# A change to a kernel

A Trainium2 kernel in raw Bass. Each change is traced through the code before it is run; then its result is given, and at the end why.

## The inputs

From the reference program:

~~~python
D_MODEL = 1024
BATCH = 1
SEQ = 512
DEPTH = 2
DEC_BATCH = 8
DEC_SEQ = 8
PAST_LEN = 4096
PAGE_SIZE = 128
N_MIXERS = 2
N_HGRN_LAYERS = (DEPTH + 1) // 2
N_S5_LAYERS = DEPTH // 2
HGRN_HEAD_DIM = 128
HGRN_HEADS = D_MODEL // HGRN_HEAD_DIM
HGRN_CHUNK = 32
S5_GROUP_CH = 16
S5_GROUPS = D_MODEL // S5_GROUP_CH
S5_STATE = 64
S5_DT_MIN = 1e-3
S5_DT_MAX = 1e-1
D_FF = 2816
MACARON_SCALE = 0.5
EPS = 1e-6
GATE_FLOOR = 1e-30
kernel_name = "hgrn2_s5_macaron_hybrid_step"
_drawn_inputs = setup_inputs
def setup_inputs(seed: int = 0) -> dict:
    key = jax.random.key(seed)
    ks = iter(jax.random.split(key, 32))
    f32 = jnp.float32
    def nrm(shape, scale):
        return jax.random.normal(next(ks), shape, f32) * scale
    def gain(shape):
        return 1.0 + nrm(shape, 0.02)
    D, F = D_MODEL, D_FF
    G, GC, P = S5_GROUPS, S5_GROUP_CH, S5_STATE
    H, K = HGRN_HEADS, HGRN_HEAD_DIM
    NA, NB = N_HGRN_LAYERS, N_S5_LAYERS
    return {
        "x_prompt": nrm((BATCH, SEQ, D), 1.0),
        "x_sample": nrm((DEC_BATCH, DEC_SEQ, D), 1.0),
        "state_hgrn": nrm((NA, DEC_BATCH, H, K, K), 0.3),
        "state_s5_re": nrm((NB, DEC_BATCH, G, P), 0.1),
        "state_s5_im": nrm((NB, DEC_BATCH, G, P), 0.1),
        "ln_ffn1": gain((DEPTH, D)),
        "ffn1_w_in": nrm((DEPTH, D, 2 * F), D ** -0.5),
        "ffn1_w_out": nrm((DEPTH, F, D), F ** -0.5),
        "ln_mix": gain((DEPTH, D)),
        "ln_ffn2": gain((DEPTH, D)),
        "ffn2_w_in": nrm((DEPTH, D, 2 * F), D ** -0.5),
        "ffn2_w_out": nrm((DEPTH, F, D), F ** -0.5),
        "hgrn_lb_logits": nrm((DEPTH, D), 0.1),
        "hgrn_w_in": nrm((NA, D, 4 * D), D ** -0.5),
        "hgrn_gnorm": gain((NA, K)),
        "hgrn_w_out": nrm((NA, D, D), D ** -0.5),
        "s5_a_re": -0.5 + nrm((NB, G, P), 0.01),
        "s5_a_im": jnp.pi * jnp.arange(P, dtype=f32) + nrm((NB, G, P), 0.01),
        "s5_log_dt": jax.random.uniform(next(ks), (NB, G), f32, math.log(S5_DT_MIN), math.log(S5_DT_MAX)),
        "s5_b_re": nrm((NB, G, P, GC), (2 * GC) ** -0.5),
        "s5_b_im": nrm((NB, G, P, GC), (2 * GC) ** -0.5),
        "s5_c_re": nrm((NB, G, GC, P), (2 * P) ** -0.5),
        "s5_c_im": nrm((NB, G, GC, P), (2 * P) ** -0.5),
        "s5_d": nrm((NB, D), 1.0),
        "s5_w_glu": nrm((NB, D, 2 * D), D ** -0.5),
        "ln_final": gain((D,)),
    }
def setup_inputs(seed=0):
    import zlib
    import numpy as np
    out = dict(_drawn_inputs(seed))
    spreads = {}
    factors = {'ln_ffn1': 3.681,
     'ln_ffn2': 5.747,
     'hgrn_gnorm': 15.982,
     's5_a_re': 16.727,
     's5_c_re': 24.504,
     's5_c_im': 24.648,
     'ln_final': 7.822}
    for name, (base, spread) in spreads.items():
        noise = np.random.default_rng([zlib.crc32(name.encode()), seed]).standard_normal(out[name].shape)
        drawn = base * np.exp(spread * noise) if base else spread * noise
        out[name] = __import__('jax').numpy.asarray(drawn.astype(out[name].dtype))
    for name, factor in factors.items():
        out[name] = (out[name] * factor).astype(out[name].dtype)
    return out
~~~

## The kernel

This version passes the check below. Parts that the changes do not touch are left out, as marked.

~~~python
from contextlib import ExitStack
import concourse.bass as bass
from concourse import mybir
F32 = mybir.dt.float32
F32R = mybir.dt.float32r
I32 = mybir.dt.int32
U8 = mybir.dt.uint8
ALU = mybir.AluOpType
ACT = mybir.ActivationFunctionType
D_MODEL = 1024
SEQ = 512
DEC_BATCH = 8
DEC_SEQ = 8
D_FF = 2816
HEADS = 8
GROUPS = 64
GROUP_CH = 16
STATE = 64
EPS = 1e-6
GATE_FLOOR = 1e-30
P = 128
SAMPLE = DEC_BATCH * DEC_SEQ
T = SEQ + SAMPLE
HALF = T // 2
BANK = 512
NK = D_MODEL // P
CHUNKS = SEQ // P
F_GROUPS = (12, 10)
HALVINGS = (1, 2, 4, 8, 16, 32, 64)
LEVELS = 1 + len(HALVINGS)
SAMPLE_LEVELS = 4
LIFT = 8
BLOCKS = T // LIFT
PROMPT_BLOCKS = SEQ // LIFT
ST = GROUPS // 2
SUPER = 8
STEPS = PROMPT_BLOCKS // SUPER
ST_CT = ST // NK
# ... lines 39 to 43 left out
        self.kind, self.name, self.pairs, self.kt, self.cols = kind, name, pairs, kt, cols
# ... lines 45 to 52 left out
    at = {"pair": 0, "tile": 0}
# ... lines 54 to 68 left out
        self.eng, self.sem, self.base, self.n = eng, sem, 0, 0
# ... lines 70 to 74 left out
        done, self.base, self.n = self.n, self.base + self.n, 0
        return done
def build_trunk(nc, x_prompt, x_sample, state_hgrn, state_s5_re, state_s5_im, ln_ffn1, ffn1_w_in, ffn1_w_out,
# ... lines 78 to 80 left out
    PH, END = phases()
    place = {"at": nc.sbuf_base + (-nc.sbuf_base) % 64}
    limit = nc.sbuf_usable_end
    def sb(name, shape, dt=F32, at=None):
        size = 1 if dt == U8 else 4
        for n in shape[1:]:
            size *= n
        size += -size % 32
        where = place["at"] if at is None else at
        if at is None:
            place["at"] += size
        assert where + size <= limit, (name, where + size, limit)
        return nc.alloc_sbuf_tensor_at(name, shape, dt, offset=where)
    x = sb("x", [P, NK, T])
    h_at = place["at"]
    h_hi = sb("h_hi", [P, NK, T], F32R)
    h_lo = sb("h_lo", [P, NK, T], F32R)
# ... lines 98 to 100 left out
    rstd = sb("rstd", [P, T])
    ssq = sb("ssq", [P, T])
    sq = sb("sq", [P, T])
    ident = sb("ident", [P, P])
    ones = sb("ones", [P, P])
    eps_t = sb("eps_t", [P, 1])
    vec = sb("vec", [P, P])
# ... lines 108 to 135 left out
    c_pow = sb("c_pow", [P, 2, ST_CT, (LIFT + 1) * GROUP_CH])
# ... lines 137 to 140 left out
    kz = sb("kz", [2 * GROUP_CH, ST_CT, (2 * LIFT - 1) * GROUP_CH])
# ... lines 142 to 145 left out
    o_hi = sb("o_hi", [P, NK, T], F32R)
    o_lo = sb("o_lo", [P, NK, T], F32R)
# ... lines 148 to 156 left out
    k_tok = sb("k_tok", [P, CHUNKS + 1, P])
# ... lines 158 to 183 left out
    fs_rows = sb("fs_rows", [P, 2, 2, P], at=e_at)
    assert place["at"] <= limit
# ... lines 186 to 191 stand in the diff
    m_i = [sb(f"m_i{n}", [P, P], I32, at=mask_at + 4 * P * n) for n in range(4)]
    m_f = [sb(f"m_f{n}", [P, P], F32, at=mask_at + 4 * P * (4 + n)) for n in range(4)]
# ... lines 194 to 199 stand in the diff
        return ctx.enter_context(nc.semaphore(name))
    with ctx:
# ... lines 202 to 213 left out
        full = [sem(f"full{s}") for s in range(2)]
        free = [sem(f"free{s}") for s in range(2)]
# ... lines 216 to 220 left out
        ssq_done = sem("ssq_done")
# ... lines 222 to 236 left out
        cpart_done = sem("cpart_done")
        tap_full = sem("tap_full")
# ... lines 239 to 245 stand in the diff
        sc_full = sem("sc_full")
        sc_read = sem("sc_read")
# ... lines 248 to 250 left out
        kt_full = sem("kt_full")
        ktok_done = sem("ktok_done")
# ... lines 253 to 266 left out
        o_ready = sem("o_ready")
# ... lines 268 to 297 left out
        z_ready = sem("z_ready")
# ... lines 299 to 305 stand in the diff
                up_at[p.name] = at
                at += 2 * p.pairs
        COL = {"ln_ffn1": 0, "ln_mix": 16, "ln_ffn2": 32, "ln_final": 48, "lb": 56, "s5_d": 72, "gnorm": 80}
        NVEC = 81
        NORMS = [(COL["ln_ffn1"], 0), (COL["ln_mix"], 1), (COL["ln_ffn2"], 2), (COL["ln_ffn1"] + NK, 3),
                 (COL["ln_mix"] + NK, None), (COL["ln_ffn2"] + NK, 4), (COL["ln_final"], None)]
        MAKES = {("down", ("ffn1_0", 1)): 1, ("hgrn_out", ("hgrn", 0)): 2, ("down", ("ffn2_0", 1)): 3,
# ... lines 313 to 318 stand in the diff
            return flat[:, bass.ds(i * w, n * w)]
# ... lines 320 to 329 left out
        def _(sp):
# ... lines 331 to 358 left out
            def load_pair(ph, i):
                for j in range(2):
                    sp.wait_ge(w_ready[j], i + ph.pair0)
                    sp.wait_ge(begun, 1)
                    dst = w_raw[j][:, 0:ph.size].rearrange("p (a k c) -> p a k c", a=ph.cols, c=P)
                    src = w_source(ph, j, i)
                    if ph.cols == 2:
                        for a in range(2):
                            sp.dma_start(dst[:, a], src[a]).then_inc(w_dma[j], 16)
                    else:
                        for r in range(2):
                            k0, k1 = r * ph.kt // 2, (r + 1) * ph.kt // 2
                            sp.dma_start(dst[:, 0, k0:k1], src[0][:, k0:k1]).then_inc(w_dma[j], 16)
            def load_piece(ct):
# ... lines 373 to 375 left out
                for r, (b_d, c_d) in enumerate(((s5_b_re, s5_c_re), (s5_b_im, s5_c_im))):
                    b_v = b_d[0].rearrange("g p c -> (g p) c").rearrange("(a s q) c -> a q s c", s=ST_CT, q=P)
# ... lines 378 to 380 left out
                        sp.dma_start(c_in[:, r, d], c_v[ct]).then_inc(pin, 16)
# ... lines 382 to 388 stand in the diff
                sp.wait_ge(s_out_done, h + 1)
# ... lines 390 to 395 left out
            for ph in PH:
# ... lines 397 to 416 left out
                elif ph.kind == "glu":
                    load_pair(ph, 0)
                    sp.wait_ge(ssq_done, 5 * NK)
# ... lines 420 to 426 stand in the diff
                        sp.dma_start(wi[ct][:], wi_d[ct]).then_inc(wy_ld[ct], 16)
# ... lines 428 to 430 left out
                    for ct in range(2, NK):
                        sp.wait_ge(y_full, ct - 1)
                        sp.dma_start(wc[ct % 2][:], wc_d[ct]).then_inc(wy_ld[ct % 2], 16)
                        sp.dma_start(wi[ct % 2][:], wi_d[ct]).then_inc(wy_ld[ct % 2], 16)
# ... lines 435 to 438 left out
                    for r, s in enumerate((re_s, im_s)):
                        v = s[0].rearrange("b g p -> b (g p)").rearrange("b (s q) -> (b s) q", q=P)
# ... lines 441 to 446 stand in the diff
                    with sp.Fori(int(ph is PH[0]), ph.pairs) as i:
                        load_pair(ph, i)
                    if ph.kind == "hgrn_out":
# ... lines 450 to 456 stand in the diff
                    sp.dma_start(y_sample.rearrange("b t d -> (b t) d"), y_rows[0:SAMPLE, c, :]).then_inc(y_st, 16)
# ... lines 458 to 463 stand in the diff
        def _(pool):
            nc.gpsimd.memset(ident[:], 0.0).then_inc(begun, 1)
            nc.gpsimd.memset(ones[:], 1.0).then_inc(consts, 1)
            nc.gpsimd.memset(eps_t[:], EPS).then_inc(consts, 1)
# ... lines 468 to 472 left out
            nc.gpsimd.memset(kz[:], 0.0).then_inc(s_st[0], 1)
# ... lines 474 to 481 left out
            def rest(ph, j, i):
                pool.wait_ge(w_hi_done[j], i + (ph.pair0 + 1))
                n = ph.size
                nc.gpsimd.tensor_tensor(w_lo[j][:, 0:n], w_raw[j][:, 0:n], f32(w_hi[j][:, 0:n]), ALU.subtract)\
                    .then_inc(w_ready[j], 1)
# ... lines 487 to 500 left out
            for n, ph in enumerate(PH):
                if ph.kind == "hgrn_in":
# ... lines 503 to 507 left out
                    with pool.Fori(0, HEADS // 2 - 1) as i:
                        rest(ph, 0, i * 2 + 2)
                        rest(ph, 1, i * 2 + 2)
                        states(i * 2 + 1, 1, i)
                        rest(ph, 0, i * 2 + 3)
# ... lines 513 to 520 stand in the diff
                            rest(ph, j, i)
        @block.scalar
        def _(act):
            act.dma_start(x_rows[:, 0:CHUNKS, :], x_prompt[0].rearrange("(c p) d -> p c d", p=P)).then_inc(x_in, 16)
            act.dma_start(x_rows[0:SAMPLE, CHUNKS, :], x_sample.rearrange("b t d -> (b t) d")).then_inc(x_in, 16)
# ... lines 526 to 530 left out
            def split(ph, j, i, prev, i_prev):
                if prev is not None:
                    if i_prev is None:
                        s, n = prev.last_use(j)
                        act.wait_ge(full[s], n)
                    elif prev.kind == "glu":
                        for s in range(2):
                            act.wait_ge(full[s], i_prev * 2 + (prev.tile0 + j + 1))
                    elif prev.cols == 2:
                        act.wait_ge(full[1], i_prev * 2 + (prev.tile0 + j + 1))
                    else:
                        act.wait_ge(full[j], i_prev + (prev.tile0 + 1))
                act.wait_ge(w_dma[j], i * 32 + (ph.pair0 * 32 + 32))
                nc.scalar.activation(w_hi[j][:, 0:ph.size], w_raw[j][:, 0:ph.size], ACT.Copy).then_inc(w_hi_done[j], 1)
# ... lines 545 to 551 stand in the diff
                    split(ph, 0, i + 1, ph, i)
                elif n + 1 < len(PH):
                    split(PH[n + 1], 0, 0, ph, None)
            def norm_tile(r, m, taken):
                gain, fill = NORMS[r]
# ... lines 557 to 563 stand in the diff
            def root(r):
                act.wait_ge(norm_full, r + 1)
                nc.scalar.activation(halves(sq[:]), ps[:, 4:6, 0:HALF], ACT.Sqrt, scale=1.0 / D_MODEL, bias=eps_t[:])\
                    .then_inc(sd_done, 1)
            act.wait_ge(vec_full, 1)
            nc.scalar.activation(vec[:, 0:NVEC], ps[:, 0, 0:NVEC], ACT.Copy).then_inc(vec_done, 1)
            act.wait_ge(vec_done, 1)
# ... lines 571 to 576 stand in the diff
                def unit(i, j, last=False):
# ... lines 578 to 582 left out
                    act.wait_ge(free[0], t + 1)
# ... lines 584 to 595 left out
            def ffn_down(n, ph):
                r = MAKES.get((ph.kind, ph.name))
                pieces = ph.kind == "down" and ph.name[0] == "ffn1_0"
                def unit(i, j, last=False):
                    split_next(n, ph, j, i, last)
                    if pieces:
                        ct = i + ph.name[1] * (NK // 2)
                        if j == 0:
# ... lines 604 to 608 left out
                            nc.scalar.activation(o[STATE:P], v[STATE:P, :, 1], ACT.Copy).then_inc(ct_done, 1)
# ... lines 610 to 618 left out
                        else:
# ... lines 620 to 641 stand in the diff
                    for j in range(2):
                        unit(i, j)
                for j in range(2):
                    unit(ph.pairs - 1, j, last=True)
            def hgrn(n_ph, ph):
                def project_f(n, b):
                    act.wait_ge(free[1], n * 2 + (ph.tile0 + 1))
                    nc.scalar.activation(k_t[b][:], pre[:], ACT.Sigmoid, scale=-1.0).then_inc(sig_done, 1)
                    if not isinstance(n, int) or n:
                        act.wait_ge(qk_done, n * LEVELS - (LEVELS - 2))
                    nc.scalar.activation(f_t[:], pre[:], ACT.Sigmoid).then_inc(sig_done, 1)
                def project_g(n, b):
                    act.wait_ge(free[1], n * 2 + (ph.tile0 + 2))
                    nc.scalar.activation(s_g[b][:], pre[:], ACT.Silu).then_inc(silu_g, 1)
                def take_turned(m, bank_done, dst, done):
                    act.wait_ge(bank_done, m + 1)
                    if not isinstance(m, int) or m:
                        act.wait_ge(o_full, m)
# ... lines 660 to 666 stand in the diff
                    nc.scalar.activation(sq[:, 0:SEQ], ps[:, 5, :], ACT.Square)
                    nc.scalar.activation(sq[:, SEQ:T], ps[:, 4, 0:SAMPLE], ACT.Square).then_inc(osq_done, 1)
                    act.wait_ge(r_full, m + 1)
                    nc.scalar.activation(halves(sq[:]), ps[:, 6:8, 0:HALF], ACT.Sqrt, scale=1.0 / P, bias=eps_t[:])\
                        .then_inc(osd_done, 1)
                def o_high(head):
                    if head is not None:
                        act.wait_ge(og_done, head + 1)
                        act.wait_ge(begun, 1)
                        nc.scalar.activation(cols(o_hi, head), ssq[:], ACT.Copy).then_inc(o_hi_done, 1)
                def step(n, b, m, before, last=False):
                    if n is not None:
                        if isinstance(n, int) and n == 0:
                            split(ph, 1, 0, PH[n_ph - 1], None)
                            root(READS[(ph.kind, ph.name)])
                        else:
                            split(ph, 1, n, ph, n - 1)
                        project_f(n, b)
# ... lines 685 to 697 stand in the diff
                    if m is not None:
                        tail(m)
# ... lines 700 to 708 left out
            def s5(n, ph):
# ... lines 710 to 768 left out
                def unit(i, j, last=False):
                    split_next(n, ph, j, i, last)
                    t = i * 2 + (ph.tile0 + j)
                    act.wait_ge(full[1], t + 1)
                    act.wait_ge(gs_done, i * 2 + j)
                    nc.scalar.activation(halves(t_s[:]), pair(1), ACT.Sigmoid).then_inc(free[1], 1)
# ... lines 775 to 777 left out
                with act.Fori(1, ph.pairs - 1) as i:
                    for j in range(2):
                        unit(i, j)
                for j in range(2):
# ... lines 782 to 792 stand in the diff
            V = nc.vector
            def norm_tile(r, m):
                gain, fill = NORMS[r]
                if fill is not None:
                    dve.wait_ge(h_hi_done, m + (fill * NK + 1))
                    V.scalar_tensor_tensor(out=cols(h_lo, m), in0=cols(x, m), scalar=vec[:, bass.ds(m + gain, 1)],
                                           in1=f32(cols(h_hi, m)), op0=ALU.mult, op1=ALU.subtract).then_inc(h_ready, 1)
                dve.wait_ge(ssq_done, m + r * NK)
                dve.wait_ge(sq_done, m + (r * NK + 1))
                V.tensor_tensor(ssq[:], ssq[:], sq[:], ALU.add).then_inc(ssq_done, 1)
# ... lines 803 to 807 left out
            def reciprocal(r):
                dve.wait_ge(sd_done, r + 1)
                V.reciprocal(rstd[:], sq[:]).then_inc(rstd_done, 1)
                dve.wait_ge(rstd_done, r + 1)
# ... lines 812 to 961 left out
            def b_part(ct):
# ... lines 963 to 968 left out
                for g in range(2):
                    rows = slice(STATE * g, STATE * (g + 1))
# ... lines 971 to 990 left out
            def ffn_up(ph):
# ... lines 992 to 1008 left out
                first = 0
                if ph is PH[0]:
# ... lines 1011 to 1024 left out
                    first = 4
# ... lines 1026 to 1028 left out
            def down(ph):
# ... lines 1030 to 1035 left out
                scale = 1.0 if ph.kind == "hgrn_out" else 0.5
# ... lines 1037 to 1060 left out
            def hgrn(ph):
                reciprocal(1)
                link(V.memset(score[:], 0.0))
                def level(m, b, n):
# ... lines 1065 to 1096 left out
                def take(dst, s, n, k):
                    dve.wait_ge(full[s], n * 2 + (ph.tile0 + k + 1))
                    scaled(dst, s).then_inc(free[s], 1)
                def gates(n, b):
                    dve.wait_ge(sig_done, n * 2 + 2)
# ... lines 1102 to 1108 stand in the diff
                    for c in range(1, CHUNKS):
                        decay = e_t[:, 560 + c:561 + c]
                        out = s_chunk[:, c, :] if c < CHUNKS - 1 else s_end[b][:]
                        if c == CHUNKS - 1:
                            dve.wait_ge(s_st[b], turn * 32 + 1)
                        ins = V.scalar_tensor_tensor(out=out, in0=s_chunk[:, c - 1, :], scalar=decay, in1=kv(c),
                                                     op0=ALU.mult, op1=ALU.add)
# ... lines 1116 to 1121 stand in the diff
                    V.tensor_tensor(sv, sv, ps[:, 6:8, :], ALU.add).then_inc(s_out_done, 1)
                    dve.wait_ge(silu_g, m + 1)
                    dve.wait_ge(o_ready, m)
# ... lines 1125 to 1128 left out
                    V.scalar_tensor_tensor(out=ssq[:, SEQ:T], in0=ps[:, 4, 0:SAMPLE], scalar=gn,
                                           in1=s_g[b][:, SEQ:T], op0=ALU.mult, op1=ALU.mult).then_inc(on_done, 1)
                def invert(head, quarter):
                    if head is not None:
                        dve.wait_ge(osd_done, head + 1)
                        at = slice(quarter * T // 4, (quarter + 1) * T // 4)
                        V.reciprocal(o_rs[:, at], sq[:, at]).then_inc(inv_done, 1)
                def normalise(head):
                    if head is not None:
                        dve.wait_ge(on_done, head + 1)
                        dve.wait_ge(inv_done, head * 4 + 4)
                        V.tensor_tensor(ssq[:], ssq[:], o_rs[:], ALU.mult).then_inc(og_done, 1)
                def o_rest(head):
                    if head is not None:
                        dve.wait_ge(o_hi_done, head + 1)
                        V.tensor_tensor(cols(o_lo, head), ssq[:], f32(cols(o_hi, head)), ALU.subtract).then_inc(o_ready, 1)
                def step(n, b, m, turn, before):
                    links = int(n is not None) + (CHUNKS - 1 if m is not None else 0)
# ... lines 1147 to 1188 stand in the diff
                link.settle()
                step(1, 1, 0, 0, None)
# ... lines 1191 to 1203 left out
            def s5(ph):
# ... lines 1205 to 1246 left out
                before = s5_s[:, :, :, PROMPT_BLOCKS:].rearrange("p r s b -> p r b s")
# ... lines 1248 to 1271 left out
                def unit(i, j):
                    t = i * 2 + (ph.tile0 + j)
                    m = i * 2 + j
                    dve.wait_ge(full[0], t + 1)
                    dve.wait_ge(free[1], t + 1)
                    V.tensor_tensor(halves(t_a[:]), pair(0), halves(t_s[:]), ALU.mult).then_inc(free[0], 1)
                    dve.wait_ge(free[0], t + 1)
                    V.tensor_tensor(cols(x, m), cols(x, m), t_a[:], ALU.add).then_inc(gs_done, 1)
                    norm_tile(5, m)
                with dve.Fori(0, ph.pairs) as i:
                    for j in range(2):
# ... lines 1283 to 1296 stand in the diff
            def turn(out, t, n=P, w=P):
                return M.transpose(out, t, ident[0:n, 0:n])
            def sum_tokens(r):
                pe.wait_ge(ssq_done, NK * (r + 1))
                pe.wait_ge(consts, 3)
                if r:
                    pe.wait_ge(sd_done, r)
                if r == 2:
                    pe.wait_ge(og_done, HEADS)
                if r == 5:
                    pe.wait_ge(y_read, NK)
                for h in range(2):
                    ins = M.matmul(ps[:, 4 + h, 0:HALF], ones[:], ssq[:, h * HALF:(h + 1) * HALF], start=True, stop=True)
                ins.then_inc(norm_full, 1)
            def product(ph, j, a, i, hi, lo, before=None, part=None):
                k0, k1 = part or (0, ph.kt)
                s, t = (a, i * 2 + (ph.tile0 + j)) if ph.cols == 2 else (j, i + ph.tile0)
                if k0 == 0:
                    pe.wait_ge(w_ready[j], i + (ph.pair0 + 1))
                    pe.wait_ge(free[s], t)
                for k in range(k0, k1):
                    if before is not None:
                        before(k)
                    at = (a * ph.kt + k) * P
                    for n, (w, v) in enumerate(((w_hi, hi), (w_hi, lo), (w_lo, hi))):
                        for h in range(2):
                            ins = M.matmul(ps[:, 2 * s + h, 0:HALF], w[j][:, at:at + P], v[:, k, h * HALF:(h + 1) * HALF],
                                           start=k == 0 and n == 0, stop=k == ph.kt - 1 and n == 2)
                if k1 == ph.kt:
                    ins.then_inc(full[s], 1)
            def tokens(m):
                b = 4 + 2 * (m % 2)
                if m >= 2:
                    pe.wait_ge(x_read, m - 1)
                for c in range(CHUNKS):
                    turn(ps[:, b, c * P:(c + 1) * P], x_rows[:, c, m * P:(m + 1) * P])
                turn(ps[:, b + 1, 0:SAMPLE], x_rows[0:SAMPLE, CHUNKS, m * P:(m + 1) * P], SAMPLE).then_inc(x_full, 1)
            pe.wait_ge(consts, 3)
            pe.wait_ge(vec_in, 7 * 16)
            turn(ps[:, 0, 0:NVEC], vec_rows[0:NVEC, :], NVEC).then_inc(vec_full, 1)
            pe.wait_ge(x_in, 32)
            tokens(0)
# ... lines 1339 to 1348 stand in the diff
            turn(ps[:, 7, 0:3 * ST], lam_in[0:3 * ST, :], 3 * ST).then_inc(vec_full, 1)
            def reads_norm(ph):
                r = READS[(ph.kind, ph.name)]
                fill = NORMS[r][1]
                def before(k):
                    pe.wait_ge(h_ready, fill * NK + k + 1)
# ... lines 1355 to 1357 left out
            def ffn_up(ph):
                first = reads_norm(ph) if (ph.kind, ph.name) in READS else None
# ... lines 1360 to 1387 left out
            def down(ph):
                pieces = ph.name[0] == "ffn1_0"
                made = up_at.get(ph.name, 0)
                def before(k):
                    if ph.kind == "hgrn_out":
                        pe.wait_ge(o_ready, k + 1)
                    elif k == 0:
                        pe.wait_ge(g_ready, made + ph.kt - 1)
                    elif k == ph.kt - 1:
                        pe.wait_ge(g_ready, made + ph.kt)
                hi, lo = (o_hi, o_lo) if ph.kind == "hgrn_out" else (g_hi, g_lo)
                ct0 = ph.name[1] * (NK // 2)
# ... lines 1400 to 1415 stand in the diff
                    pe.wait_ge(sd_done, 1)
                pair_of(0, before)
                with pe.Fori(1, ph.pairs) as i:
                    pair_of(i)
            def hgrn(ph):
                def level(m, b, n):
                    if n == 0:
                        if not isinstance(m, int) or m:
                            pe.wait_ge(on_done, m)
                            pe.wait_ge(osd_done, m)
                        pe.wait_ge(gates_done, m + 1)
                    else:
                        pe.wait_ge(qk_done, m * LEVELS + n)
                    if n >= 2:
                        pe.wait_ge(sc_read, m * LEVELS + (n - 1))
                    for c in range(CHUNKS):
                        at = slice(c * P, (c + 1) * P)
                        ins = M.matmul(ps[:, 4 + n % 2, at], k_t[b][:, at], q_t[b][:, at], start=True, stop=True)
                    if n < SAMPLE_LEVELS:
                        ins = M.matmul(ps[0:SAMPLE, 6 + n % 2, 0:SAMPLE], k_t[b][:, SEQ:T], q_t[b][:, SEQ:T],
                                       start=True, stop=True)
                    ins.then_inc(sc_full, 1)
                def turned(t, done):
                    for c in range(CHUNKS):
                        turn(ps[:, 6, c * P:(c + 1) * P], t[:, c * P:(c + 1) * P])
                    turn(ps[0:SAMPLE, 7, 0:P], t[:, SEQ:T]).then_inc(done, 1)
                def v_turned(m):
# ... lines 1443 to 1457 stand in the diff
                        ins = M.matmul(ps[:, 6 + h, :], k_tok[0:SAMPLE, CHUNKS, :], v, start=True, stop=True)
                    ins.then_inc(kvs_full, 1)
                    pe.wait_ge(sc_read, m * LEVELS + LEVELS)
# ... lines 1461 to 1475 left out
                    for h in range(2):
                        ins = M.matmul(ps[:, 6 + h, 0:HALF], ones[:], sq[:, h * HALF:(h + 1) * HALF], start=True, stop=True)
# ... lines 1478 to 1494 stand in the diff
                step(1, 1, 0)
                with pe.Fori(0, HEADS // 2 - 1) as i:
# ... lines 1497 to 1499 left out
            def s5(ph):
# ... lines 1501 to 1545 left out
                def outputs(ct):
# ... lines 1547 to 1551 left out
                    for g in range(G_CT):
                        st, g2 = g // 2, g % 2
                        rows = slice(STATE * g2, STATE * (g2 + 1))
# ... lines 1555 to 1609 left out
                for a in (1, 0):
                    product(ph, 1, a, 0, z_hi, z_lo)
                with pe.Fori(1, ph.pairs) as i:
                    for j in range(2):
                        for a in (1, 0):
# ... lines 1615 to 1628 stand in the diff
_OUTS = [(1, SEQ, D_MODEL), (DEC_BATCH, DEC_SEQ, D_MODEL), (1, 1, HEADS, P, P), (1, 1, GROUPS, STATE),
         (1, 1, GROUPS, STATE), (1, DEC_BATCH, HEADS, P, P), (1, DEC_BATCH, GROUPS, STATE),
# ... lines 1631 to 1647 left out
~~~

## The check

Each version is built for the chip and then run in the instruction-level simulator with its race detector on. The run must end, and the outputs must be finite and agree with the reference within bounds. A version can fail by a data race, a semaphore race, a deadlock, NaN or inf, wrong values, a read of memory that it has not written, or a refusal by the build. The simulator fills memory that was never written with NaN and refuses most reads of bytes that still belong to an earlier tile.

## Change 1, to the kernel above

~~~diff
--- before.py
+++ after.py
@@ -186,6 +186,7 @@
     s5_v = sb("s5_v", [P, 2, ST, BLOCKS], at=h_at)
     s5_s = sb("s5_s", [P, 2, ST, BLOCKS], at=h_at + 4 * NK * T)
     y_n = sb("y_n", [P, NK, T], at=h_at)
+    y_rs = sb("y_rs", [P, 8], at=h_at + 4 * NK * T)
     y_rows = sb("y_rows", [P, CHUNKS + 1, D_MODEL], at=g_at)
     vec_rows = sb("vec_rows", [P, P], at=start_at)
     lam_in = sb("lam_in", [P, P], at=start_at + 4 * P)
@@ -194,6 +195,7 @@
     ps = nc.alloc_psum_tensor("ps", [P, 8, BANK], F32)
     wb_d = nc.dram_tensor("wb_d", (NK, P, 2, ST_CT, P), F32).ap()
     wc_d = nc.dram_tensor("wc_d", (NK, P, 2, ST_CT, P), F32).ap()
+    kz_d = nc.dram_tensor("kz_d", (NK, 2, GROUP_CH, ST_CT, (2 * LIFT - 1) * GROUP_CH), F32).ap()
     wi_d = nc.dram_tensor("wi_d", (NK, P, G_CT, P), F32).ap()
     ctx = ExitStack()
     def sem(name):
@@ -239,7 +241,14 @@
         kz_done = sem("kz_done")
         wb_st_done = sem("wb_st_done")
         wc_st_done = sem("wc_st_done")
+        kz_st_done = sem("kz_st_done")
         wi_st_done = sem("wi_st_done")
+        yt_full = sem("yt_full")
+        rms_full = sem("rms_full")
+        rms_root = sem("rms_root")
+        rms_done = sem("rms_done")
+        y_low = sem("y_low")
+        y_high = sem("y_high")
         gates_done = sem("gates_done")
         sig_done = sem("sig_done")
         silu_g = sem("silu_g")
@@ -299,7 +308,6 @@
         gs_done = sem("gs_done")
         yn_done = sem("yn_done")
         y_st = sem("y_st")
-        TILE_END = END["tile"]
         up_at, at = {}, 0
         for p in PH:
             if p.kind == "up":
@@ -313,6 +321,7 @@
                  ("down", ("ffn1_1", 1)): 4, ("glu", ("s5", 0)): 5, ("down", ("ffn2_1", 1)): 6}
         READS = {("up", ("ffn1_0", 0)): 0, ("hgrn_in", ("hgrn", 0)): 1, ("up", ("ffn2_0", 0)): 2,
                  ("up", ("ffn1_1", 0)): 3, ("up", ("ffn2_1", 0)): 5}
+        Y_BANK = [6, 0, 2, 4, 6]
         def cols(t, i, n=1):
             flat = t[:].rearrange("p a b -> p (a b)")
             w = t.shape[2]
@@ -382,7 +391,13 @@
             def matrices_stored():
                 sp.wait_ge(wb_st_done, 16 * NK)
                 sp.wait_ge(wc_st_done, 16 * NK)
-                sp.wait_ge(wi_st_done, 256 * NK)
+                sp.wait_ge(kz_st_done, 32 * NK)
+            def spread_taps(ct):
+                for t in range(LIFT):
+                    at = (LIFT - 1 - t) * GROUP_CH
+                    for g in range(2):
+                        dst = wi_d[ct, t * GROUP_CH:(t + 1) * GROUP_CH].rearrange("c (s g) q -> g c s q", g=2)[g]
+                        sp.dma_start(dst, kz_d[ct, g, :, :, at:at + P]).then_inc(wi_st_done, 16)
             def s_load(h, b):
                 sp.dma_start(s_in[b][:], state_hgrn[0, :, h].rearrange("b k v -> k b v")).then_inc(s_ld[b], 16)
             def s_store(h, b):
@@ -420,7 +435,7 @@
                     for r, s in enumerate((state_s5_re, state_s5_im)):
                         v = s[0].rearrange("b g p -> b (g p)").rearrange("b (s q) -> (b s) q", q=P)
                         sp.dma_start(st_rows[:, r], v.rearrange("(h r) q -> r h q", h=2)).then_inc(rows_ld, 16)
-                    matrices_stored()
+                    sp.wait_ge(wi_st_done, 256 * NK)
                     for ct in range(2):
                         sp.dma_start(wb[ct][:], wb_d[ct]).then_inc(wb_ld[ct], 16)
                         sp.dma_start(wc[ct][:], wc_d[ct]).then_inc(wy_ld[ct], 16)
@@ -441,6 +456,10 @@
                         sp.dma_start(v.rearrange("(h r) q -> r h q", h=2), fs_rows[:, r]).then_inc(f_st, 16)
                     with sp.Fori(1, ph.pairs) as i:
                         load_pair(ph, i)
+                elif ph.kind == "down" and ph.name[0] == "ffn2_0":
+                    with sp.Fori(0, ph.pairs) as i:
+                        load_pair(ph, i)
+                        spread_taps(i + ph.name[1] * (NK // 2))
                 else:
                     if ph is PH[0]:
                         load_pair(ph, 0)
@@ -450,7 +469,8 @@
                         for h in (HEADS - 2, HEADS - 1):
                             s_store(h, h % 2)
             for c in range(CHUNKS + 1):
-                sp.wait_ge(free[c % 2], TILE_END + c // 2 + 1)
+                sp.wait_ge(y_low, c + 1)
+                sp.wait_ge(y_high, c + 1)
                 if c < CHUNKS:
                     sp.dma_start(y_prompt[0, c * P:(c + 1) * P, :], y_rows[:, c, :]).then_inc(y_st, 16)
                 else:
@@ -458,6 +478,7 @@
             sp.wait_ge(y_st, 16 * (CHUNKS + 1))
             sp.wait_ge(f_st, 64)
             matrices_stored()
+            sp.wait_ge(wi_st_done, 256 * NK)
             for b in range(2):
                 sp.wait_ge(s_st[b], 32 * HEADS // 2 + 1)
         @block.gpsimd
@@ -513,8 +534,8 @@
                         rest(ph, 1, i * 2 + 3)
                         states(i * 2 + 2, 0, i + 1)
                     rest(PH[n + 1], 0, 0)
+                    rest(PH[n + 1], 1, 0)
                     states(HEADS - 1, 1, HEADS // 2 - 1)
-                    rest(PH[n + 1], 1, 0)
                 else:
                     with pool.Fori(int(ph.kind == "hgrn_out"), ph.pairs) as i:
                         for j in range(2):
@@ -545,7 +566,8 @@
             def split_next(n, ph, j, i, last):
                 if j == 0:
                     if isinstance(i, int) and i == 0:
-                        split(ph, 1, 0, PH[n - 1] if n else None, None)
+                        if n and ph.kind != "hgrn_out":
+                            split(ph, 1, 0, PH[n - 1], None)
                     else:
                         split(ph, 1, i, ph, i - 1)
                 elif not last:
@@ -557,7 +579,10 @@
                 act.wait_ge(*taken)
                 act.wait_ge(ssq_done, m + r * NK)
                 act.wait_ge(begun, 1)
-                if fill is not None:
+                if r == len(NORMS) - 1:
+                    nc.scalar.activation(cols(y_n, m), cols(x, m), ACT.Copy, scale=vec[:, bass.ds(m + gain, 1)])\
+                        .then_inc(yn_done, 1)
+                elif fill is not None:
                     nc.scalar.activation(cols(h_hi, m), cols(x, m), ACT.Copy, scale=vec[:, bass.ds(m + gain, 1)])\
                         .then_inc(h_hi_done, 1)
                 nc.scalar.activation(sq[:], cols(x, m), ACT.Square).then_inc(sq_done, 1)
@@ -571,6 +596,8 @@
             for m in range(NK):
                 if m == 2:
                     split(PH[0], 0, 0, None, None)
+                if m == 5:
+                    split(PH[0], 1, 0, None, None)
                 norm_tile(0, m, (x_read, m + 1))
             def ffn_up(n, ph):
                 base = up_at[ph.name]
@@ -620,22 +647,20 @@
                             act.wait_ge(cpart_done, ct + 1)
                             act.wait_ge(begun, 1)
                             act.dma_start(wc_d[ct].rearrange("p r s q -> p (r s) q"),
-                                          c_pow[:, :, :, GROUP_CH:].rearrange("p r s q -> p (r s) q"))                               .then_inc(wc_st_done, 16)
+                                          c_pow[:, :, :, GROUP_CH:].rearrange("p r s q -> p (r s) q"))\
+                               .then_inc(wc_st_done, 16)
                     if r is not None:
                         norm_tile(r, i * 2 + j, (free[j], i + (ph.tile0 + 1)))
                     if pieces and j == 1:
                         act.wait_ge(tap_full, ct + 1)
-                        act.wait_ge(wi_st_done, ct * 256)
+                        act.wait_ge(kz_st_done, ct * 32)
                         nc.scalar.activation(kz[:, :, P - GROUP_CH:],
                                              ps[0:2 * GROUP_CH, 6, :].rearrange("p (s q) -> p s q", q=P), ACT.Copy)\
                             .then_inc(kz_done, 1)
                         act.wait_ge(kz_done, ct + 1)
                         act.wait_ge(begun, 1)
-                        rows = wi_d[ct].rearrange("(t c) (s g) q -> t g c s q", c=GROUP_CH, g=2)
-                        for t in range(LIFT):
-                            for g in range(2):
-                                at = (LIFT - 1 - t) * GROUP_CH
-                                act.dma_start(rows[t, g], kz[GROUP_CH * g:GROUP_CH * (g + 1), :, at:at + P])                                   .then_inc(wi_st_done, 16)
+                        for g in range(2):
+                            act.dma_start(kz_d[ct, g], kz[GROUP_CH * g:GROUP_CH * (g + 1)]).then_inc(kz_st_done, 16)
                 for j in range(2):
                     unit(0, j)
                 with act.Fori(1, ph.pairs - 1) as i:
@@ -660,7 +685,6 @@
                     nc.scalar.activation(dst[:, 0:CHUNKS, :].rearrange("p c q -> p (c q)"), ps[:, 6, :], ACT.Copy)
                     nc.scalar.activation(dst[0:SAMPLE, CHUNKS, :], ps[0:SAMPLE, 7, 0:P], ACT.Copy).then_inc(done, 1)
                 def tail(m):
-                    take_turned(m, kt_full, k_tok, ktok_done)
                     act.wait_ge(o_full, m + 1)
                     if not isinstance(m, int) or m:
                         act.wait_ge(og_done, m)
@@ -685,13 +709,17 @@
                     if m is not None:
                         act.wait_ge(wb_st_done, 16 * NK)
                         act.wait_ge(wc_st_done, 16 * NK)
-                        act.wait_ge(wi_st_done, 256 * NK)
+                        act.wait_ge(kz_st_done, 32 * NK)
                         take_turned(m, vt_full, v_tok, vtok_done)
                     if n is not None:
                         if last:
                             split(PH[n_ph + 1], 0, 0, ph, None)
                         else:
                             split(ph, 0, n + 1, ph, n)
+                    if n is None and m is not None:
+                        split(PH[n_ph + 1], 1, 0, ph, None)
+                    if m is not None:
+                        take_turned(m, kt_full, k_tok, ktok_done)
                     o_high(before)
                     if n is not None:
                         project_g(n, b)
@@ -782,11 +810,16 @@
                     unit(ph.pairs - 1, j, last=True)
             for n, ph in enumerate(PH):
                 {"up": ffn_up, "down": ffn_down, "hgrn_in": hgrn, "hgrn_out": ffn_down, "glu": s5}[ph.kind](n, ph)
-            root(6)
-            for c in range(1, CHUNKS + 1, 2):
-                act.wait_ge(full[1], TILE_END + c // 2 + 1)
-                nc.scalar.activation(y_rows[:, c, :].rearrange("p (h d) -> p h d", h=2), ps[:, 2:4, :], ACT.Copy)\
-                    .then_inc(free[1], 1)
+            act.wait_ge(rms_full, 1)
+            nc.scalar.activation(y_rs[:, 0:CHUNKS], ps[:, 4, 0:CHUNKS], ACT.Sqrt, scale=1.0 / D_MODEL, bias=eps_t[:])
+            nc.scalar.activation(y_rs[0:SAMPLE, CHUNKS:CHUNKS + 1], ps[0:SAMPLE, 4, CHUNKS:CHUNKS + 1], ACT.Sqrt,
+                                 scale=1.0 / D_MODEL, bias=eps_t[0:SAMPLE]).then_inc(rms_root, 1)
+            act.wait_ge(rms_done, 1)
+            for c in range(CHUNKS + 1):
+                n = P if c < CHUNKS else SAMPLE
+                act.wait_ge(yt_full, c + 1)
+                nc.scalar.activation(y_rows[0:n, c, 0:BANK], ps[0:n, Y_BANK[c], :], ACT.Copy, scale=y_rs[0:n, c:c + 1])\
+                    .then_inc(y_low, 1)
         @block.vector
         def _(dve):
             link = Chain(dve, dve_link)
@@ -1102,7 +1135,7 @@
                     link(V.tensor_scalar(f_t[:], f_t[:], lb_c[:, bass.ds(n, 1)], lb[:, bass.ds(n, 1)], ALU.mult, ALU.add))
                     V.tensor_scalar(f_t[:], f_t[:], GATE_FLOOR, None, ALU.max)
                     V.tensor_scalar(k_t[b][:], k_t[b][:], lb_c[:, bass.ds(n, 1)], None, ALU.mult).then_inc(gates_done, 1)
-                def tail(m, b, turn):
+                def chain(m, b, turn):
                     kv = lambda c: ps[:, 4, c * P:(c + 1) * P]
                     dve.wait_ge(kvp_full, m + 1)
                     link(V.tensor_copy(s_chunk[:, 0, :], kv(0)))
@@ -1116,6 +1149,7 @@
                         if c < CHUNKS - 1:
                             link(ins)
                     ins.then_inc(chain_done, 1)
+                def tail(m, b):
                     dve.wait_ge(kvs_full, m + 1)
                     dve.wait_ge(decay_done, m + 1)
                     sv = s_out[b][:].rearrange("p b v -> p (b v)").rearrange("p (h w) -> p h w", h=2)
@@ -1147,42 +1181,42 @@
                     mb = 1 - b
                     if m is not None:
                         level(m, mb, 0)
+                        level(m, mb, 1)
                     if n is not None:
                         take(q_t[b][:], 0, n, 0)
-                    if m is not None:
-                        level(m, mb, 1)
                     invert(before, 0)
                     if m is not None:
                         level(m, mb, 2)
+                        level(m, mb, 3)
                     if n is not None:
                         if not isinstance(n, int) or n:
                             dve.wait_ge(silu_g, n)
                         take(pre[:], 1, n, 0)
+                    if m is not None:
+                        level(m, mb, 4)
                     invert(before, 1)
                     if m is not None:
-                        level(m, mb, 3)
-                    invert(before, 2)
-                    if m is not None:
-                        level(m, mb, 4)
+                        level(m, mb, 5)
                     if n is not None:
                         gates(n, b)
-                    invert(before, 3)
+                    if m is not None:
+                        level(m, mb, 6)
                     if n is not None:
                         if not isinstance(n, int) or n:
                             dve.wait_ge(vt_full, n)
                         take(v_t[:], 0, n, 1)
                     if m is not None:
-                        level(m, mb, 5)
+                        level(m, mb, 7)
+                    invert(before, 2)
+                    invert(before, 3)
                     normalise(before)
                     if m is not None:
-                        level(m, mb, 6)
+                        chain(m, mb, turn)
                     o_rest(before)
-                    if m is not None:
-                        level(m, mb, 7)
                     if n is not None:
                         take(pre[:], 1, n, 1)
                     if m is not None:
-                        tail(m, mb, turn)
+                        tail(m, mb)
                     assert link.n == links, (link.n, links)
                 link.settle()
                 step(0, 0, None, None, None)
@@ -1283,14 +1317,15 @@
                         unit(i, j)
             for ph in PH:
                 {"up": ffn_up, "down": down, "hgrn_in": hgrn, "hgrn_out": down, "glu": s5}[ph.kind](ph)
-            reciprocal(6)
-            for k in range(NK):
-                V.scalar_tensor_tensor(out=y_n[:, k], in0=x[:, k], scalar=vec[:, COL["ln_final"] + k:COL["ln_final"] + k + 1],
-                                       in1=rstd[:], op0=ALU.mult, op1=ALU.mult).then_inc(yn_done, 1)
-            for c in range(0, CHUNKS + 1, 2):
+            dve.wait_ge(rms_root, 1)
+            V.reciprocal(y_rs[:, 0:CHUNKS], y_rs[:, 0:CHUNKS])
+            V.reciprocal(y_rs[0:SAMPLE, CHUNKS:CHUNKS + 1], y_rs[0:SAMPLE, CHUNKS:CHUNKS + 1]).then_inc(rms_done, 1)
+            dve.wait_ge(rms_done, 1)
+            for c in range(CHUNKS + 1):
                 n = P if c < CHUNKS else SAMPLE
-                dve.wait_ge(full[0], TILE_END + c // 2 + 1)
-                V.tensor_copy(y_rows[0:n, c, :].rearrange("p (h d) -> p h d", h=2), ps[0:n, 0:2, :]).then_inc(free[0], 1)
+                dve.wait_ge(yt_full, c + 1)
+                V.tensor_scalar(y_rows[0:n, c, BANK:], ps[0:n, Y_BANK[c] + 1, :], y_rs[0:n, c:c + 1], None, ALU.mult)\
+                    .then_inc(y_high, 1)
         @block.tensor
         def _(pe):
             M = nc.tensor
@@ -1339,10 +1374,10 @@
             tokens(1)
             pe.wait_ge(vec_done, 1)
             for m in range(NK):
+                if m + 2 < NK:
+                    tokens(m + 2)
                 for a in range(2):
                     product(PH[0], 0, a, 0, h_hi, h_lo, lambda k: pe.wait_ge(h_ready, k + 1), (m, m + 1))
-                if m + 2 < NK:
-                    tokens(m + 2)
             sum_tokens(0)
             pe.wait_ge(lam_ld, 48)
             pe.wait_ge(dt_done, 1)
@@ -1400,16 +1435,17 @@
                 def pair_of(i, first=None):
                     if pieces:
                         c_turned(i + ct0)
-                    ahead = first is not None and ph.kind == "hgrn_out"
-                    if not ahead:
+                    begun_at = None
+                    if first is not None and ph.kind == "hgrn_out":
+                        begun_at = HEADS - 2
+                        product(ph, 0, 0, i, hi, lo, first, (begun_at, HEADS - 1))
+                        product(ph, 1, 0, i, hi, lo, None, (begun_at, HEADS - 1))
+                        product(ph, 0, 0, i, hi, lo, first, (HEADS - 1, HEADS))
+                    else:
                         product(ph, 0, 0, i, hi, lo, first)
-                    else:
-                        product(ph, 0, 0, i, hi, lo, first, (0, ph.kt - 1))
-                        product(ph, 1, 0, i, hi, lo, None, (0, ph.kt - 1))
-                        product(ph, 0, 0, i, hi, lo, first, (ph.kt - 1, ph.kt))
                     if pieces:
                         b_turned(i + ct0)
-                    product(ph, 1, 0, i, hi, lo, None, (ph.kt - 1, ph.kt) if ahead else None)
+                    product(ph, 1, 0, i, hi, lo, None, (HEADS - 1, HEADS) if begun_at else None)
                     if pieces:
                         taps(i + ct0)
                 if pieces:
@@ -1443,15 +1479,17 @@
                     pe.wait_ge(free[0], m * 2 + (ph.tile0 + 2))
                     pe.wait_ge(sc_read, m * LEVELS + SAMPLE_LEVELS)
                     turned(v_t, vt_full)
-                def tail(m, b):
+                def k_turned(m, b):
                     pe.wait_ge(qk_done, m * LEVELS + LEVELS)
                     pe.wait_ge(vtok_done, m + 1)
                     turned(k_t[b], kt_full)
+                def chunk_adds(m):
                     pe.wait_ge(ktok_done, m + 1)
                     pe.wait_ge(sc_read, m * LEVELS + (LEVELS - 1))
                     for c in range(CHUNKS):
                         ins = M.matmul(ps[:, 4, c * P:(c + 1) * P], k_tok[:, c, :], v_tok[:, c, :], start=True, stop=True)
                     ins.then_inc(kvp_full, 1)
+                def tail(m, b):
                     pe.wait_ge(vseq_done, m + 1)
                     for h in range(2):
                         v = v_seq[:, 4 * h:4 * h + 4, :].rearrange("p b v -> p (b v)")
@@ -1478,17 +1516,29 @@
                     ins.then_inc(r_full, 1)
                 def step(n, b, m):
                     first = reads_norm(ph) if isinstance(n, int) and n == 0 else None
-                    parts = [(0, 0, 0, 4), (0, 0, 4, 8), (0, 1, 0, 4), (0, 1, 4, 8), (1, 0, 0, 4), (1, 0, 4, 8),
-                             (1, 1, 0, 3), (1, 1, 3, 6), (1, 1, 6, 8)]
-                    for at, (j, a, k0, k1) in enumerate(parts):
-                        if n is not None:
-                            product(ph, j, a, n, h_hi, h_lo, first if (j, a) == (0, 0) else None, (k0, k1))
-                        if m is not None and at < LEVELS:
-                            level(m, 1 - b, at)
+                    cuts = (3, 6, 9, 13, 16, 19, 22, 25, 28, 30, 32)
+                    done = 0
+                    for at, cut in enumerate(cuts):
+                        while n is not None and done < cut:
+                            tile, k0 = divmod(done, NK)
+                            k1 = min(NK, k0 + cut - done)
+                            product(ph, tile // 2, tile % 2, n, h_hi, h_lo, first if tile == 0 else None, (k0, k1))
+                            done += k1 - k0
+                        if n is None and at < HEADS - 2:
+                            j, k = divmod(2 * at, HEADS - 2)
+                            product(out_ph, j, 0, 0, o_hi, o_lo, lambda k: pe.wait_ge(o_ready, k + 1), (k, k + 2))
+                        if m is not None:
+                            if at < LEVELS:
+                                level(m, 1 - b, at)
                             if at == SAMPLE_LEVELS:
                                 v_turned(m)
+                            if at == LEVELS:
+                                k_turned(m, 1 - b)
+                            if at == LEVELS + 1:
+                                chunk_adds(m)
                     if m is not None:
                         tail(m, 1 - b)
+                out_ph = PH[PH.index(ph) + 1]
                 pe.wait_ge(wbst_done, NK)
                 pe.wait_ge(kz_done, NK)
                 step(0, 0, None)
@@ -1615,14 +1665,23 @@
                             product(ph, j, a, i, z_hi, z_lo)
             for ph in PH:
                 {"up": ffn_up, "down": down, "hgrn_in": hgrn, "hgrn_out": down, "glu": s5}[ph.kind](ph)
-            sum_tokens(6)
             pe.wait_ge(yn_done, NK)
             for c in range(CHUNKS + 1):
-                s, n = c % 2, P if c < CHUNKS else SAMPLE
-                pe.wait_ge(free[s], TILE_END + c // 2)
+                n = P if c < CHUNKS else SAMPLE
+                if c == 1:
+                    pe.wait_ge(ssq_done, len(NORMS) * NK)
+                    for d in range(CHUNKS):
+                        M.matmul(ps[:, 4, d:d + 1], ssq[:, d * P:(d + 1) * P], ones[:, 0:1], start=True, stop=True)
+                    M.matmul(ps[0:SAMPLE, 4, CHUNKS:CHUNKS + 1], ssq[:, SEQ:T], ones[:, 0:1], start=True, stop=True)\
+                     .then_inc(rms_full, 1)
+                if c == 3:
+                    pe.wait_ge(rms_root, 1)
+                if c == 4:
+                    pe.wait_ge(y_low, 1)
+                    pe.wait_ge(y_high, 1)
                 for k in range(NK):
-                    ins = turn(ps[0:n, 2 * s + k // 4, (k % 4) * P:(k % 4 + 1) * P], y_n[:, k, c * P:c * P + n])
-                ins.then_inc(full[s], 1)
+                    ins = turn(ps[0:n, Y_BANK[c] + k // 4, (k % 4) * P:(k % 4 + 1) * P], y_n[:, k, c * P:c * P + n])
+                ins.then_inc(yt_full, 1)
 _INS = ["x_prompt", "x_sample", "state_hgrn", "state_s5_re", "state_s5_im", "ln_ffn1", "ffn1_w_in", "ffn1_w_out",
         "ln_mix", "ln_ffn2", "ffn2_w_in", "ffn2_w_out", "hgrn_lb_logits", "hgrn_w_in", "hgrn_gnorm", "hgrn_w_out",
         "s5_a_re", "s5_a_im", "s5_log_dt", "s5_b_re", "s5_b_im", "s5_c_re", "s5_c_im", "s5_d", "s5_w_glu", "ln_final"]
~~~

### Trace

1. Hunks in order.
- `y_rs` [P, 8] at `h_at + 4*NK*T`, the bytes of `h_lo`; DRAM `kz_d`; semaphores `kz_st_done`, `yt_full`, `rms_full`, `rms_root`, `rms_done`, `y_low`, `y_high`; `TILE_END` goes; `Y_BANK` comes.
- SP: `spread_taps` copies `kz_d` to `wi_d` in the `ffn2_0` down phases; `matrices_stored` waits `kz_st_done`; the glu phase waits `wi_st_done`; output stores wait `y_low` and `y_high`.
- Pool: `rest(PH[n+1], 1, 0)` moves before the last `states`.
- ACT: slot-1 splits move (first phase to norm tile 5, `hgrn_out` into the last HGRN step); `norm_tile` for r=6 writes `y_n`; `kz` is stored by two DMAs; `take_turned(kt_full)` moves earlier; new output tail.
- DVE: `tail` splits into `chain` and `tail`; levels are re-interleaved; new output tail.
- PE: `tokens(m+2)` precedes the product; `down` starts `hgrn_out` at k=6; `step` has 11 cuts and runs part of the `hgrn_out` product when `n is None`; new output tail.

2. `kz_d`: is every byte written before it is read? `kz[16g:16g+16]` is [16, 4, 240] and `kz_d[ct, g]` is the same. Two DMAs give 32 per ct, matching `act.wait_ge(kz_st_done, ct * 32)` before the next overwrite and `32 * NK` = 256 in total. `spread_taps` reads [16, 4, 128] at `at` from 112 down to 0, so it ends at 240 at most. There are 8 × 2 DMAs of 16, or 256 per ct; two phases of four pairs give ct 0..7 and 2048.

3. Does SP read `kz_d` too early? `spread_taps` has no wait of its own. ACT waits `kz_st_done, 32 * NK` in HGRN steps with an m, and only later splits feed `w_hi_done`, Pool's `w_ready`, and SP's `sp.wait_ge(w_ready[j], i + ph.pair0)` in `load_pair`, which precedes the spread. That path orders it. The glu loads of `wi_d` wait for `wi_st_done` 2048 directly.

4. First phase: `split(PH[0], 1, 0, None, None)` at m=5 needs `w_dma[1]` at 32. `load_pair` issues slot 1 directly after slot 0, with `w_ready[1]` at 0, so it depends on no later ACT work. `tokens(m+2)` waits `x_read` at m+1. The product following it waits `h_ready` m+1, a result made from x tile m, which is a stronger condition. No cycle here.

5. HGRN middle step, n=3, m=2. Cuts 3, 6, 9, 13, 16, 19, 22, 25, 28, 30, 32 cover tiles of 8 each without a gap: at=2 does k 6..8 of tile 0 and 0..1 of tile 1. Levels 0..7 run at at=0..7, `v_turned` at 4, `k_turned` at 8 and `chunk_adds` at 9.
ACT takes `vt_full`, splits slot 0, takes `kt_full`, then runs `o_high` and `project_g`. DVE reaches level 7 after `gates` and `take(v_t)`, whose inputs PE gives by at=7, then `normalise`, `chain` (needing `kvp_full` from at=9, which needs `ktok_done`), then `o_rest`. ACT's `kt_full` take does not wait for `o_rest`, so this step advances.

6. Last step, n None, m=7. On PE the added lines are `if n is None and at < HEADS - 2:` and `j, k = divmod(2 * at, HEADS - 2)`. With `HEADS - 2` = 6:
- at=0: (0, 0), slot 0, k 0..1.
- at=1: (0, 2).
- at=2: (0, 4).
- at=3: (1, 0), slot 1, k 0..1.
- at=4: (1, 2).
- at=5: (1, 4).
At at=0, `k0 == 0` waits `w_ready[0]` for `hgrn_out` pair 0. ACT's `split(PH[n_ph + 1], 0, 0, ph, None)` sits in the preceding `last` step, so this wait can be met.

7. At at=3, `k0 == 0` again executes `pe.wait_ge(w_ready[j], i + (ph.pair0 + 1))` with j=1, i=0 and the phase `hgrn_out`. Who raises `w_ready[1]` to that value? Only Pool's `rest(PH[n + 1], 1, 0)`, which first executes `pool.wait_ge(w_hi_done[j], i + (ph.pair0 + 1))`. Its place before the last `states` removes that block, but it still needs ACT's slot-1 split of `hgrn_out` pair 0.

8. Where does ACT issue that split? `split_next` now skips it: `if n and ph.kind != "hgrn_out":`. The replacement is in `step`:
`take_turned(m, vt_full, v_tok, vtok_done)`, then `if n is None and m is not None:` and `split(PH[n_ph + 1], 1, 0, ph, None)`.
Thus for m=7 the take precedes the split on the same engine. The Trainium skill's PSUM page says ScalarE's queue is strict FIFO, so the split cannot pass the blocked take.

9. `take_turned` begins with `act.wait_ge(bank_done, m + 1)`, here `vt_full` ≥ 8. `turned(v_t, vt_full)` raises it once per head, consistent with DVE's `dve.wait_ge(vt_full, n)`. After heads 0..6 it is 7. The eighth increment is from `v_turned(7)`, called by PE under `if at == SAMPLE_LEVELS:`, so at=4.

10. Could PE reach at=4 another way? Each trip runs the product, then the level, then `v_turned`. The at=3 product is before even level 3 of that trip. The wait is a PE instruction in program order, and the only reordering the TensorE page gives is pulling LDWEIGHTS ahead of in-flight MATMULs; it gives no passage past an unmet semaphore wait. The transposes of at=4 are matmuls behind it.
The chain is therefore:
- PE at=3 waits for `w_ready[1]` from Pool.
- Pool waits for `w_hi_done[1]` from ACT's split.
- ACT waits for `vt_full` 8 from PE at=4.
This closes.

11. Is the old value of `w_ready[1]` enough by chance? The last HGRN pair raises it to the phase's `pair0` for `hgrn_out`; the wait asks for one more. The HGRN projections of heads 0..7 supply no extra count, and the printed split, rest and product all use the same `pair0 + 1` numbering. The final calls of `step` are left out on each engine. However, ACT's and PE's bodies test `n is None` and DVE's tests `n is not None`, `last` is a separate case, and slot 1 of `hgrn_out` pair 0 has no other printed split, so the drain step for head 7 is where these branches meet.

12. Remaining places, briefly. In `down`, the `hgrn_out` pieces 6..7 and 7..8 complete the 0..6 done above, `start` falling at k=0 and `stop` at k=7. In the output tail, chunk 0 uses banks 6 and 7; the row sums go to bank 4 before chunk 1; chunk 3 takes bank 4 only after `rms_root`; chunk 4 reuses 6 and 7 only after `y_low` and `y_high` reach 1. `ssq_done` at 56 matches seven norms of 8. `yn_done` at 8 follows ACT's waits on `free[j]` for all eight tiles, so banks 0..3 are drained. ACT reads bank `Y_BANK[c]` and DVE the next one, so they do not share a bank. `y_rs` and `y_n` reuse `h_lo` and `h_hi` after the last up phase. Nothing fails here.

13. Ranking: the three-engine cycle between PE, Pool and ACT in the last HGRN step is met on every schedule, because it is made of program order and counts. It precedes the second half of the kernel and the output tail. No race or illegal operand was found ahead of it. The forecast is a hang, with PE at the slot-1 wait for `w_ready[1]` and ACT at `vt_full` 8.

Verdict before the run: it deadlocks (chance of passing: 4 in 100).

### Result

The version deadlocked.

~~~text
DeadlockException: Deadlock detected!
simulate(): machine quiescent with 6 timeline(s) still parked — deadlock:
  Core 0: PL waits for ACT, ACT waits for PE, PE waits for PL.
  The program has branches, so an instruction said to be still to come may never run.
  Core 0: PL is stuck at I-1603 (TensorTensor, kernel.py:506): w_hi_done1 (Sem112) is 27 and must be >= 28. ACT I-2589 (Activation, kernel.py:565) would add 1, but comes 4 instructions after I-2584, where ACT is stuck; 41 more instructions would add to it.
  Core 0: ACT is stuck at I-2584 (EventSemaphore, just before kernel.py:685): vt_full (Sem159) is 7 and must be >= 8. PE I-9666 (Matmult, kernel.py:1333) would add 1, but comes 41 instructions after I-9619, where PE is stuck.
  Core 0: PE is stuck at I-9619 (EventSemaphore, just before kernel.py:1358): w_ready1 (Sem114) is 27 and must be >= 28. PL I-1603 (TensorTensor, kernel.py:506) would add 1, but PL is stuck at it; 14 more instructions would add to it.
  Core 0: DVE is stuck at I-5571 (EventSemaphore, just before kernel.py:1116): sc_full (Sem156) is 59 and must be >= 60. PE I-9639 (Matmult, kernel.py:1471) would add 1, but comes 18 instructions after I-9619, where PE is stuck; 4 more instructions would add to it.
  Core 0: SP is stuck at I-533 (EventSemaphore, just before kernel.py:380): w_ready1 (Sem114) is 27 and must be >= 28. PL I-1603 (TensorTensor, kernel.py:506) would add 1, but PL is stuck at it; 14 more instructions would add to it.
~~~

## Trying a fix

Steps 7 to 10 of the trace found this cycle: PE needs `w_ready1` at 28, Pool `w_hi_done1` at 28, ACT `vt_full` at 8. The slot-1 split must be issued before ACT's wait for `v_turned(7)`; moving it there keeps the early `hgrn_out` product whole.

~~~diff
--- before.py
+++ after.py
@@ -711,4 +711,6 @@
                         act.wait_ge(wc_st_done, 16 * NK)
                         act.wait_ge(kz_st_done, 32 * NK)
+                        if n is None:
+                            split(PH[n_ph + 1], 1, 0, ph, None)
                         take_turned(m, vt_full, v_tok, vtok_done)
                     if n is not None:
@@ -717,6 +719,4 @@
                         else:
                             split(ph, 0, n + 1, ph, n)
-                    if n is None and m is not None:
-                        split(PH[n_ph + 1], 1, 0, ph, None)
                     if m is not None:
                         take_turned(m, kt_full, k_tok, ktok_done)
~~~

The split now waits only for head 7's projections, finished in the preceding step, and for pair 0's load, which SP has already passed. Pool can then raise `w_ready1` to 28 and PE reaches at=4, where `vt_full` becomes 8. The split still happens once, so no count changes. The remaining risk is code never reached so far: the resumed `hgrn_out` accumulation, `spread_taps` and the new output tail. Their printed counts and banks agree, which favours a pass. Chance of passing: 82 in 100.

The patched version passed the check.

The pass confirms that the cycle is gone and that the resumed `hgrn_out` sums, `spread_taps` and the output tail hold in the simulator; the patched version was not run on a chip. The patch cures the fault. It gives up only the old order of ACT's split and `vt_full` take. The forecast's reading of the split's wait rests on the left-out `last_use`. Starting slot 1 on PE after `v_turned(7)` would also break this cycle by the printed order; it was not run.

## Why change 1 failed

The rule comes from the code: an engine runs its waits in program order, so a wait must not need, directly or through other engines, an increment that the same engine issues only after that wait. Before the change, PE began the `hgrn_out` product only in `down`, after the HGRN steps, and ACT split slot 1 in `split_next`; nothing in an HGRN step needed that split.

A chip would be harmed too: the cycle is of real semaphore waits, and the Trainium skill's page on debugging hangs lists an unsatisfiable set of waits as a hang (not run on a chip).

The trace in hindsight. The forecast of a hang was right. Steps 6 to 10 decided it, and they hold. The result settles step 11's doubt about old counts: `w_ready1` was 27 and needed 28. DVE and SP were also parked, DVE on a later `sc_full` and SP on the same `w_ready1`, so both are consequences. Step 11 rested partly on left-out final `step` calls, and the message confirms it for this step. Step 12 named no second fault, and the patched version passed with those parts unchanged. In step 5 the ranges for at=2 must be read without their last number: k 6 and 7 of tile 0 and k 0 of tile 1.

To carry over. When a wait is moved earlier, as by starting a product in another phase's last step, trace its semaphore back through each engine in program order, and check that no producer first waits on something that the waiting engine issues only after that wait.
